# Scratch destination of the final-norm squares on the Scalar engine, in the hybrid conv/MLA/MoE trunk

A Trainium2 kernel in raw Bass, reviewed for correctness before it was run.

## The reference

~~~python
import jax, jax.numpy as jnp
from jax import lax
import numpy as np
D_MODEL = 1024
BATCH = 1
SEQ = 256
DEPTH = 2
CHUNK = 64
Q_BLOCK = 128
CONV_WIDTH = 1024
CONV_GROUPS = 16
CONV_K = 3
MLA_HEADS = 16
QK_NOPE = 64
QK_ROPE = 32
V_DIM = 64
Q_LORA = 256
KV_LORA = 128
ROPE_THETA = 10000.0
N_BRANCH = 2
D_FF_DENSE = 2816
N_EXPERTS = 8
TOP_K = 2
D_FF_EXPERT = 1792
N_DENSE = (DEPTH + 1) // 2
N_MOE = DEPTH // 2
EPS = 1e-6
IN_SIZES = (CONV_WIDTH, CONV_WIDTH, CONV_WIDTH, Q_LORA, KV_LORA + QK_ROPE, N_BRANCH * D_MODEL)
IN_COLS = sum(IN_SIZES)
kernel_name = "hybrid_shortconv_mla_moe_trunk"
def rmsnorm(x, g):
    xf = x.astype(jnp.float32)
    inv = lax.rsqrt(jnp.mean(xf * xf, axis=-1, keepdims=True) + EPS)
    return (xf * inv).astype(x.dtype) * g
def rope_tables(positions):
    inv_freq = ROPE_THETA ** (-jnp.arange(0, QK_ROPE, 2, dtype=jnp.float32) / QK_ROPE)
    ang = positions.astype(jnp.float32)[..., None] * inv_freq
    return jnp.cos(ang), jnp.sin(ang)
def apply_rope(t, cos, sin):
    t1, t2 = jnp.split(t, 2, axis=-1)
    cos = cos.astype(t.dtype)
    sin = sin.astype(t.dtype)
    return jnp.concatenate([t1 * cos - t2 * sin, t1 * sin + t2 * cos], axis=-1)
def short_conv_mixer(gate_b, gate_c, u, conv_w, w_out):
    z = gate_c * u
    z = lax.conv_general_dilated(
        z, conv_w.astype(z.dtype), window_strides=(1,), padding=[(CONV_K - 1, 0)],
        dimension_numbers=("NWC", "WIO", "NWC"), feature_group_count=CONV_WIDTH)
    return (gate_b * z) @ w_out
def chunk_causal_attention(q_nope, q_rope, k_nope, k_rope, v):
    B, S, H, _ = q_nope.shape
    n_blk = S // Q_BLOCK
    scale = (QK_NOPE + QK_ROPE) ** -0.5
    k_chunk = jnp.arange(S) // CHUNK
    def to_blocks(t):
        return jnp.moveaxis(t.reshape((B, n_blk, Q_BLOCK) + t.shape[2:]), 1, 0)
    def one_block(args):
        blk, qn, qr = args
        s = (jnp.einsum("bqhd,bkhd->bhqk", qn, k_nope).astype(jnp.float32)
             + jnp.einsum("bqhr,bkr->bhqk", qr, k_rope).astype(jnp.float32)) * scale
        q_chunk = (blk * Q_BLOCK + jnp.arange(Q_BLOCK)) // CHUNK
        mask = k_chunk[None, :] <= q_chunk[:, None]
        s = jnp.where(mask[None, None], s, -jnp.inf)
        p = jax.nn.softmax(s, axis=-1).astype(v.dtype)
        return jnp.einsum("bhqk,bkhd->bqhd", p, v)
    o = lax.map(one_block, (jnp.arange(n_blk), to_blocks(q_nope), to_blocks(q_rope)))
    return jnp.moveaxis(o, 0, 1).reshape(B, S, H, V_DIM)
def mla_mixer(c_q, c_kv_full, cos, sin, g_q, g_kv, w_uq, w_ukv, w_o):
    B, S, _ = c_q.shape
    c_q = rmsnorm(c_q, g_q)
    q = (c_q @ w_uq).reshape(B, S, MLA_HEADS, QK_NOPE + QK_ROPE)
    q_nope = q[..., :QK_NOPE]
    q_rope = apply_rope(q[..., QK_NOPE:], cos[:, :, None, :], sin[:, :, None, :])
    c_kv = rmsnorm(c_kv_full[..., :KV_LORA], g_kv)
    k_rope = apply_rope(c_kv_full[..., KV_LORA:], cos, sin)
    kv = (c_kv @ w_ukv).reshape(B, S, MLA_HEADS, QK_NOPE + V_DIM)
    k_nope = kv[..., :QK_NOPE]
    v = kv[..., QK_NOPE:]
    o = chunk_causal_attention(q_nope, q_rope, k_nope, k_rope, v)
    return o.reshape(B, S, MLA_HEADS * V_DIM) @ w_o
def swiglu(t, w_gate, w_up, w_down):
    return (jax.nn.silu(t @ w_gate) * (t @ w_up)) @ w_down
def moe_swiglu(x, w_router, w_gate, w_up, w_down):
    B, S, D = x.shape
    t = x.reshape(B * S, D)
    logits = (t @ w_router).astype(jnp.float32)
    top_vals, top_idx = lax.top_k(logits, TOP_K)
    top_w = jax.nn.softmax(top_vals, axis=-1)
    gates = jnp.sum(jax.nn.one_hot(top_idx, N_EXPERTS, dtype=jnp.float32) * top_w[..., None], axis=1)
    out = jnp.zeros_like(t)
    for e in range(N_EXPERTS):
        out = out + gates[:, e:e + 1].astype(t.dtype) * swiglu(t, w_gate[e], w_up[e], w_down[e])
    return out.reshape(B, S, D)
def setup_inputs(seed: int = 0) -> dict:
    key = jax.random.key(seed)
    ks = jax.random.split(key, 32)
    def nrm(k, shape, fan_in):
        return jax.random.normal(k, shape, jnp.float32) * (fan_in ** -0.5)
    def gain(k, shape):
        return 1.0 + 0.05 * jax.random.normal(k, shape, jnp.float32)
    x = jax.random.normal(ks[0], (BATCH, SEQ, D_MODEL), jnp.float32)
    offset = jax.random.randint(ks[1], (BATCH,), 0, 64, dtype=jnp.int32) * CHUNK
    positions = offset[:, None] + jnp.arange(SEQ, dtype=jnp.int32)[None, :]
    H = MLA_HEADS
    return {
        "x": x,
        "positions": positions,
        "norm_mix": gain(ks[2], (DEPTH, D_MODEL)),
        "w_in": nrm(ks[3], (DEPTH, D_MODEL, IN_COLS), D_MODEL),
        "b_gate": 0.02 * jax.random.normal(ks[4], (DEPTH, N_BRANCH * D_MODEL), jnp.float32),
        "conv_w": nrm(ks[5], (DEPTH, CONV_K, 1, CONV_WIDTH), CONV_K),
        "w_conv_out": nrm(ks[6], (DEPTH, CONV_WIDTH, D_MODEL), CONV_WIDTH),
        "norm_q": gain(ks[7], (DEPTH, Q_LORA)),
        "norm_kv": gain(ks[8], (DEPTH, KV_LORA)),
        "w_uq": nrm(ks[9], (DEPTH, Q_LORA, H * (QK_NOPE + QK_ROPE)), Q_LORA),
        "w_ukv": nrm(ks[10], (DEPTH, KV_LORA, H * (QK_NOPE + V_DIM)), KV_LORA),
        "w_attn_out": nrm(ks[11], (DEPTH, H * V_DIM, D_MODEL), H * V_DIM),
        "w_mix_out": nrm(ks[12], (DEPTH, D_MODEL, D_MODEL), D_MODEL),
        "norm_ffn": gain(ks[13], (DEPTH, D_MODEL)),
        "dense_w_gate": nrm(ks[14], (N_DENSE, D_MODEL, D_FF_DENSE), D_MODEL),
        "dense_w_up": nrm(ks[15], (N_DENSE, D_MODEL, D_FF_DENSE), D_MODEL),
        "dense_w_down": nrm(ks[16], (N_DENSE, D_FF_DENSE, D_MODEL), D_FF_DENSE),
        "router_w": nrm(ks[17], (N_MOE, D_MODEL, N_EXPERTS), D_MODEL),
        "moe_w_gate": nrm(ks[18], (N_MOE, N_EXPERTS, D_MODEL, D_FF_EXPERT), D_MODEL),
        "moe_w_up": nrm(ks[19], (N_MOE, N_EXPERTS, D_MODEL, D_FF_EXPERT), D_MODEL),
        "moe_w_down": nrm(ks[20], (N_MOE, N_EXPERTS, D_FF_EXPERT, D_MODEL), D_FF_EXPERT),
        "norm_final": gain(ks[21], (D_MODEL,)),
    }
def reference(x, positions, norm_mix, w_in, b_gate, conv_w, w_conv_out, norm_q, norm_kv,
              w_uq, w_ukv, w_attn_out, w_mix_out, norm_ffn, dense_w_gate, dense_w_up,
              dense_w_down, router_w, moe_w_gate, moe_w_up, moe_w_down, norm_final):
    cos, sin = rope_tables(positions)
    split_at = [int(v) for v in np.cumsum(IN_SIZES)[:-1]]
    h = x
    for layer in range(DEPTH):
        xn = rmsnorm(h, norm_mix[layer])
        proj = xn @ w_in[layer]
        gate_b, gate_c, u, c_q, c_kv_full, gate_logits = jnp.split(proj, split_at, axis=-1)
        y_a = short_conv_mixer(gate_b, gate_c, u, conv_w[layer], w_conv_out[layer])
        y_b = mla_mixer(c_q, c_kv_full, cos, sin, norm_q[layer], norm_kv[layer],
                        w_uq[layer], w_ukv[layer], w_attn_out[layer])
        g_a, g_b = jnp.split(jax.nn.sigmoid(gate_logits + b_gate[layer]), N_BRANCH, axis=-1)
        h = h + (g_a * y_a + g_b * y_b) @ w_mix_out[layer]
        xn = rmsnorm(h, norm_ffn[layer])
        i = layer // 2
        if layer % 2 == 0:
            f = swiglu(xn, dense_w_gate[i], dense_w_up[i], dense_w_down[i])
        else:
            f = moe_swiglu(xn, router_w[i], moe_w_gate[i], moe_w_up[i], moe_w_down[i])
        h = h + f
    return rmsnorm(h, norm_final)
_drawn_inputs = setup_inputs
def setup_inputs(seed=0):
    import zlib
    import numpy as np
    out = dict(_drawn_inputs(seed))
    spreads = {}
    factors = {'norm_q': 2.828, 'norm_kv': 3.466}
    for name, (base, spread) in spreads.items():
        noise = np.random.default_rng([zlib.crc32(name.encode()), seed]).standard_normal(out[name].shape)
        drawn = base * np.exp(spread * noise) if base else spread * noise
        out[name] = __import__('jax').numpy.asarray(drawn.astype(out[name].dtype))
    for name, factor in factors.items():
        out[name] = (out[name] * factor).astype(out[name].dtype)
    return out
~~~

## The kernel before

This version failed with a data race:

~~~text
RaceCondition: Single-core race (core 0)
WRITE(sg_buf_85) without proper synchronization with prior op WRITE(sg_buf_85) which is Activation instruction #824, but this WRITE is only synchronized with Activation instructions through #822.
Prior Instruction I-7057 : ACT Activation wait:S[back_made]>=13 out=[dt.float32@sg_buf_85_set:[[896, 128], [1, 512]], dt.float32@small_66_set+36:[[64, 128], [1, 1]]] in=[dt.float32@bank4_set:[[512, 128], [1, 512]], 0, 1, 0] func=ActivationFunctionType.Square  update:S[squared]++1
Current Instruction I-7059 : ACT Activation wait:S[back_made]>=14 out=[dt.float32@sg_buf_85_set:[[896, 128], [1, 512]], dt.float32@small_66_set+38:[[64, 128], [1, 1]]] in=[dt.float32@bank6_set:[[512, 128], [1, 512]], 0, 1, 0] func=ActivationFunctionType.Square  update:S[squared]++1
~~~

Parts that the change does not touch are left out, as marked.

~~~python
from contextlib import ExitStack
import concourse.bass as bass
import numpy as np
from concourse import mybir
F32 = mybir.dt.float32
F32R = mybir.dt.float32r
I32 = mybir.dt.int32
U32 = mybir.dt.uint32
ACT = mybir.ActivationFunctionType
ALU = mybir.AluOpType
AX = mybir.AxisListType.X
ds = bass.ds
P = 128
D = 1024
KC = D // P
S = 256
NT = S // P
DEPTH = 2
CHUNK = 64
CONV_K = 3
HEADS, NOPE, ROPE, VD = 16, 64, 32, 64
QK = NOPE + ROPE
RH = ROPE // 2
Q_LORA, KV_LORA = 256, 128
LAT = Q_LORA + KV_LORA + ROPE
LC = (Q_LORA + KV_LORA) // P
F_DENSE, F_EXPERT, EXPERTS = 2816, 1792, 8
EPS = 1e-6
THETA = 10000.0
SCALE = float(QK) ** -0.5
MASKED = -1e30
NB = 512
HB = 256
HC = HB // P
SLOT = 2048
G_CHUNKS = ((0, 3), (3, 3), (6, 2))
COL_B, COL_C, COL_U, COL_LAT, COL_G = 0, D, 2 * D, 3 * D, 3 * D + LAT
BLK_LAT, BLK_CU, BLK_B, BLK_GATE0, BLK_UQ, BLK_UKV, BLK_CONV, BLK_GATE, BLK_CONV1, BLK_ATT, BLK_MIX, MIXER = (
    0, 1, 5, 7, 8, 9, 10, 11, 14, 15, 17, 19)
DENSE = F_DENSE // HB
MIX = (0, MIXER + DENSE)
FFN = (MIXER, 2 * MIXER + DENSE)
SLAB_SIZES = tuple(n * NB for _, n in G_CHUNKS)
LAT_SIZES = tuple(n * LAT for _, n in G_CHUNKS)
UQ_SIZES = (2 * NB,) * 3
UKV_SIZES = (2 * NB, NB, NB)
FFN_SIZES = (SLOT,) * 3
# ... lines 48 to 60 left out
GRANULE_AHEAD = {6 * g + s: (BLK_GATE + g + 1, j) for g in range(2) for s, j in ((2, 0), (4, 1), (6, 2))}
# ... lines 62 to 64 left out
GATE_BLK = (BLK_GATE0, BLK_GATE, BLK_GATE + 1, BLK_GATE + 2)
GATE_PAIR = (PAIR_GATE0, PAIR_GATE, PAIR_GATE + 1, PAIR_GATE + 2)
GATE_SLOTS = 6
HALF = F_EXPERT // 2
HN, HK = HALF // 2, HALF // P
FIRST_KEY = 4096.0
GU_N = 2 * KC
STEPS = 2 * EXPERTS
ROUNDS = 2
RAW_SLOTS, W_SLOTS, SLOT_W = 12, 6, 1024
GRANULES = [(r, k, n) for r in range(ROUNDS) for k in range(STEPS + 1) for n in range(GU_N + HK)
            if (k < STEPS if n < GU_N else k > 0)]
SEQ = {g: i for i, g in enumerate(GRANULES)}
PER_ROUND = len(GRANULES) // ROUNDS
def granule_width(n):
    return HALF if n < GU_N else D
PAIRS_E = EXPERTS // 2
SMALL = P // 2
# ... lines 83 to 86 left out
SPLITS = []
for i in range(0, len(GRANULES), 2):
    SPLITS += [(i, 2)] if granule_width(GRANULES[i][2]) == granule_width(GRANULES[i + 1][2]) else [(i, 1), (i + 1, 1)]
SPLIT_OF = {i + x: m for m, (i, n) in enumerate(SPLITS) for x in range(n)}
def slot_history(slots):
    return [i - slots if i >= slots else None for i in range(len(GRANULES))]
RAW_BEFORE, W_BEFORE = slot_history(RAW_SLOTS), slot_history(W_SLOTS)
BETWEEN = {(STEPS - 1, 20): ("hidden", STEPS - 1, 0)}
# ... lines 95 to 107 left out
BETWEEN_ORDER = [BETWEEN[at] for at in sorted(BETWEEN)]
TURN = {what: i for i, what in enumerate(BETWEEN_ORDER)}
def build_trunk(nc, x, positions, norm_mix, w_in, b_gate, conv_w, w_conv_out, norm_q, norm_kv, w_uq, w_ukv,
# ... lines 111 to 113 left out
    with ctx:
# ... lines 115 to 128 left out
        def sem(name):
            return ctx.enter_context(nc.semaphore(name))
# ... lines 131 to 141 left out
        COL_LAT_GAIN, COL_NORM = DEPTH * CONV_K * KC, DEPTH * (CONV_K * KC + LC)
        NCOL = COL_NORM + 2 * DEPTH * KC
# ... lines 144 to 154 left out
        gain0 = small[:, 52:52 + KC]
        part_sq = small[:, 36:40].rearrange("p (t u) -> p t u", u=2)
        row_sum = small[:, 24:26]
        row_inv = (small[:, 26:28], small[:, 32:34])
        lat_scale = small[:, 28:32]
        mixed, y_hi, y_lo = regions(
            [("mixed", [P, NT, D])],
            [("y_hi", [P, D], F32R), ("y_lo", [P, D], F32R)])
        gates, xn_hi, xn_lo, _, hg = regions(
            [("gates", [P, NT, 2 * D])],
            [("xn_hi", [P, NT, D], F32R), ("xn_lo", [P, NT, D], F32R)],
            [("hg_pad", [P, NT, D]), ("hg", [P, NT, D])])
        xs, lT_hi, lT_lo, y1_hi, y1_lo = regions(
            [("xs", [P, NT, D])],
            [("lT_hi", [P, LC, S], F32R), ("lT_lo", [P, LC, S], F32R)],
            [("y1_hi", [P, D], F32R), ("y1_lo", [P, D], F32R)])
        (proj, zT, q, k, v, sg_buf, hid_buf, hT_hi_buf, hT_lo_buf, rt, gain, sel, selT, slot_no, token_slot, chosen, tri, ones, tri_r, ones_r, counts, flag, iota_i, shift, key, key_base, top, order, rank_of, moved, slot_sorted, gate_sorted, slot_gate, ang, turns, rowc, row0, pos_i, posf, freq) = regions(
            [("proj", [P, 3, NT, D]), ("zT", [P, KC, S])],
            [("q", [P, NT, HEADS * QK]), ("k", [P, NT, HEADS * QK]), ("v", [P, NT, HEADS * VD])],
            [("sg_buf", [P, HALF]), ("hid_buf", [P, HALF]),
             ("hT_hi_buf", [P, HALF], F32R), ("hT_lo_buf", [P, HALF], F32R),
             ("rt", [P, NT, 11, EXPERTS]),
# ... lines 177 to 184 left out
            [("ang", [P, 4, NT, RH]), ("turns", [P, 4, NT, RH]), ("rowc", [NCOL, P]), ("row0", [KC, P]),
             ("pos_i", [P, NT], I32), ("posf", [P, NT]), ("freq", [P, RH])])
        sg, hid = (b[:, 0:NT * HB].rearrange("p (t n) -> p t n", n=HB) for b in (sg_buf, hid_buf))
        hT_hi, hT_lo = (b[:, 0:HC * S].rearrange("p (c s) -> p c s", s=S) for b in (hT_hi_buf, hT_lo_buf))
        hT_last_hi, hT_last_lo = selT[:, 0, :, :], selT[:, 1, :, :]
# ... lines 190 to 202 left out
        bank = [ctx.enter_context(nc.psum_tensor(f"bank{i}", [P, NB], F32)) for i in range(8)]
        B_QK, B_S, B_PT, B_O = 4, 5, 6, 7
        B_T = 4
        B_LAT, B_LT = 4, 6
# ... lines 207 to 235 left out
        logits_made, lmax_made, lexp_made, rw_scaled, hT_act, hT_dve, ones_made, angle_made, sines_made = (sem(n) for n in (
            "logits_made", "lmax_made", "lexp_made", "rw_scaled", "hT_act", "hT_dve", "ones_made", "angle_made", "sines_made"))
        weighed, squared, var_made, order_made, gates_made, gate_tr, gate_in, e_fold_made, e_folded = (sem(n) for n in (
            "weighed", "squared", "var_made", "order_made", "gates_made", "gate_tr", "gate_in", "e_fold_made", "e_folded"))
        down_made, dve_link, pool_link, stored = (sem(n) for n in ("down_made", "dve_link", "pool_link", "stored"))
        B_GU, B_HT = 4, 6
        B_X, B_Y, B_GATE, B_UP = (2, 3), (0, 1), (4, 5), (6, 7)
        B_XHI, B_XLO = (4, 5, 6, 7), (2, 3, 0, 1)
        B_BACK = (4, 5, 6, 7)
        BACK_ORDER = (0, 2, 1, 3)
        OUTS = 1 + PAIRS
# ... lines 247 to 266 left out
        FIRST = [(c, j, c - c0) for j, (c0, n) in enumerate(G_CHUNKS) for c in range(c0, c0 + n)]
        LAST_OF = {c0 + n - 1: j for j, (c0, n) in enumerate(G_CHUNKS)}
# ... lines 269 to 321 left out
        def _(sp):
# ... lines 323 to 359 left out
            for L in range(DEPTH):
                B = MIX[L]
# ... lines 362 to 480 left out
        def _(act):
# ... lines 482 to 491 left out
            def square_tile(N):
                wait_residual(act, N)
                act.activation(xs[:, 0, :], h[:, 0, :], ACT.Square, accum_out=sq_sum[:, 0:1]).then_inc(sq_act, 1)
            def transposed_hi(use, dst, banks=range(4)):
                for n in banks:
# ... lines 497 to 511 left out
            def mixer(L):
                B = MIX[L]
# ... lines 514 to 531 left out
                for t in range(NT):
                    act.wait_ge((out_made, used[2])[t], (OUTS * L + 1, MIX[L] + BLK_LAT + 1)[t])
                    for n, (a, b) in enumerate(((0, Q_LORA), (Q_LORA, Q_LORA + KV_LORA))):
                        act.activation(mixed[:, t, a:b], bank[B_LAT + t][:, a:b], ACT.Square, scale=rstd[2 * L][:, t:t + 1],
                                       accum_out=lat_sq[:, 2 * n + t:2 * n + t + 1]).then_inc(lat_squared, 1)
                for t in range(NT):
                    act.activation(mixed[:, t, LAT - ROPE:LAT], bank[B_LAT + t][:, LAT - ROPE:LAT], ACT.Copy,
# ... lines 539 to 586 left out
                for n in range(HEADS + 3):
# ... lines 588 to 592 left out
                    if 1 <= n <= HEADS:
# ... lines 594 to 597 left out
                        act.activation(p_buf[:, 0:P], s_buf[:, 0:P], ACT.Exp, bias=neg_max[:, 0:1],
                                       accum_out=row_sum[:, 0:1]).then_inc(p_made, 1)
                        act.activation(p_buf[:, P:3 * P], s_buf[:, P:3 * P], ACT.Exp, bias=neg_max[:, 1:2],
                                       accum_out=row_sum[:, 1:2]).then_inc(p_made, 1)
                    if 2 <= n <= HEADS + 1:
                        act.wait_ge(p_tr, HEADS * L + n - 1)
# ... lines 604 to 615 left out
                    wait_read(act, L, GATE_PAIR[3], t)
                    act.activation(gates[:, t, :], gates[:, t, :], ACT.Sigmoid).then_inc(gate_made, 1)
                    hi(B + BLK_ATT, t + 1, SLAB_SIZES[t + 1], B)
                his(L, BLK_ATT + 1)
                hi(B + BLK_MIX, 0, SLAB_SIZES[0], B)
                transposed_hi(4 * L + 2, bT_hi, (0, 1))
                for j in (1, 2):
                    hi(B + BLK_MIX, j, SLAB_SIZES[j], B)
                transposed_hi(4 * L + 2, bT_hi, (2, 3))
                his(L, BLK_MIX + 1)
                if L == 0:
                    hi(B + MIXER, 0, SLOT, FFN[0])
                    residual_hi(1, 3, (0,))
                    hi(B + MIXER, 1, SLOT, FFN[0])
                    residual_hi(1, 3, (1,))
                else:
                    expert_hi(0)
                    residual_copies((0, 1))
                    expert_hi(2)
                    square_tile(3)
                    residual_copies((2,))
                    expert_hi(4)
            def residual_copies(banks):
                for n in banks:
                    act.wait_ge(tr_made, 28 + n + 1)
                    act.activation(hT[:, 2 * n:2 * n + 2, :], bank[B_T + n][:, :].rearrange("p (c s) -> p c s", s=S),
                                   ACT.Copy).then_inc(hT_act, 1)
            def expert_hi(first):
                for m in sorted({SPLIT_OF[first], SPLIT_OF[first + 1]}):
                    i, n = SPLITS[m]
                    for x in range(i, i + n):
                        act.wait_ge(e_raw_in[x % RAW_SLOTS], 16 * (x // RAW_SLOTS + 1))
                    if W_BEFORE[i] is None:
                        act.wait_ge(used[i // 2], MIX[1] + BLK_MIX + 2)
                    else:
                        act.wait_ge(e_used, W_BEFORE[i + n - 1] + 1)
                    act.activation(split_of(hi_slot, m), raw_of(i, n), ACT.Copy).then_inc(e_hi_made, 1)
            def silu(F, fb):
                for t in range(NT):
                    act.wait_ge((gu_made, used[1])[t], (fb + 1, F + 1)[t])
                    act.activation(sg[:, t, :], bank[B_GU + t][:, 0:HB], ACT.Silu,
                                   scale=rstd[1][:, t:t + 1]).then_inc(silu_made, 1)
            def hidden_hi(fb, dst=hT_hi):
                act.wait_ge(hid_tr, fb + 1)
                act.activation(dst[:, :, :], bank[B_HT][:, :].rearrange("p (c s) -> p c s", s=S), ACT.Copy).then_inc(hT_hi_made, 1)
            def ffn_step(F, fb, first, ahead):
                hi(F - 1, 2, SLOT, first, True)
                hidden_hi(fb - 1)
                if ahead:
                    hi(F + 1, 0, SLOT, first, True)
                    silu(F, fb)
                    hi(F + 1, 1, SLOT, first, True)
            act.dma_start(rowc[0:COL_LAT_GAIN, :], conv_w.rearrange("l k o (c p) -> (l k o c) p", p=P)).then_inc(rows_in, 16)
            r = COL_LAT_GAIN
            for part in (norm_q, norm_kv, norm_mix, norm_ffn):
                n = DEPTH * part.shape[1] // P
                act.dma_start(rowc[r:r + n, :], part.rearrange("l (c p) -> (l c) p", p=P)).then_inc(rows_in, 16)
                r += n
            act.wait_ge(ident_made, 1)
            act.activation(neg_max[:, 0:1], ident[:, 0:1], ACT.Copy)
            mixer(0)
            square_tile(1)
            F = FFN[0]
            hi(F + 1, 0, SLOT, F, True)
            act.wait_ge(rstd_made, 2)
            silu(F, 0)
            hi(F + 1, 1, SLOT, F, True)
            with act.Fori(1, DENSE - 1) as i:
                ffn_step(F + i, i, F, True)
            ffn_step(F + DENSE - 1, DENSE - 1, F, False)
            hi(F + DENSE - 1, 2, SLOT, F, True)
            silu(F + DENSE - 1, DENSE - 1)
            hi(MIX[1], 0, LAT_SIZES[0], MIX[1])
            hidden_hi(DENSE - 1, hT_last_hi)
            hi(MIX[1], 1, LAT_SIZES[1], MIX[1])
            mixer(1)
            act.wait_ge(rstd_made, 4)
            for t in range(NT):
                act.wait_ge(weighed, 2 + t + 1)
                act.activation(xn_hi[:, t, :], hg[:, t, :], ACT.Copy, scale=rstd[3][:, t:t + 1]).then_inc(xn_hi_made, 1)
            act.wait_ge(lmax_made, 1)
            for t in range(NT):
                act.activation(rt[:, t, 5, 0:1], rt[:, t, 4, 0:1], ACT.Exp, scale=rstd[3][:, t:t + 1]).then_inc(lexp_made, 1)
            def tokens_of(b):
                return bank[b][:, 0:3 * P].rearrange("p (c s) -> p c s", c=2)
            def pair_hi(r, p, q, b):
                act.wait_ge(x_hi_tr, 4 * (PAIRS_E * r + p) + q + 1)
                act.activation(xT[p % 2][:, 2 * q:2 * q + 2, 0:P + SMALL], tokens_of(b), ACT.Copy).then_inc(x_hi_in, 1)
            def pair_lo(r, p, q, b):
                act.wait_ge(x_lo_tr, 4 * (PAIRS_E * r + p) + q + 1)
                dst = xT[p % 2][:, 2 * q:2 * q + 2, :]
                act.activation(dst[:, :, P + SMALL:2 * P], tokens_of(b)[:, :, P:P + SMALL], ACT.Copy)
                act.activation(dst[:, :, 2 * P:3 * P], tokens_of(b)[:, :, 0:P], ACT.Copy).then_inc(x_lo_in, 1)
            def sel_transposed(r, p, b):
                act.wait_ge(selT_tr, PAIRS_E * r + p + 1)
                act.activation(selT[:, p % 2, :, :], bank[b][:, :].rearrange("p (x s) -> p x s", s=S), ACT.Copy).then_inc(selT_in, 1)
            def slot_gates(r, p, b):
                act.wait_ge(gate_tr, PAIRS_E * r + p + 1)
                act.activation(slot_gate[:, p % 2, :], bank[b][:, 0:2], ACT.Copy).then_inc(gate_in, 1)
            def fold_low(r, k, banks, part):
                s = small_steps(r, k)
                act.wait_ge(e_used, SEQ[r, k, (KC, GU_N)[part] - 1] + 1)
                if 2 * s + part:
                    act.wait_ge(e_folded, 2 * s + part)
                for u in range(2):
                    act.activation(fold[:, u * HN:(u + 1) * HN], bank[banks[u]][:, 0:HN], ACT.Copy).then_inc(e_fold_made, 1)
            def expert_silu(r, k, rows):
                if is_small(k):
                    act.wait_ge(e_folded, 2 * small_steps(r, k) + 1)
                else:
                    act.wait_ge(e_used, SEQ[r, k, KC - 1] + 1)
                if r or k:
                    act.wait_ge(e_hid_made, 2 * (STEPS * r + k))
                for u in range(2):
                    act.activation(sg_buf[0:rows, u * HN:(u + 1) * HN], bank[B_GATE[u]][0:rows, 0:HN], ACT.Silu).then_inc(e_silu_made, 1)
            def hidden_hi_half(r, k, q, b):
                act.wait_ge(e_hid_tr, 2 * (STEPS * r + k) + q + 1)
                if is_small(k):
                    act.activation(hT_small[k % 2][:, :, 0, :], bank[b][:, 0:HK * SMALL].rearrange("p (c s) -> p c s", s=SMALL),
                                   ACT.Copy).then_inc(e_hT_hi_made, 2)
                else:
                    c0, c1 = ((0, 4), (4, HK))[q]
                    act.activation(hT_hi_buf[:, c0 * P:c1 * P], bank[b][:, 0:(c1 - c0) * P], ACT.Copy).then_inc(e_hT_hi_made, 1)
            def output_hi(r, e):
                act.wait_ge(e_used, SEQ[r, 2 * e + 2, GU_N + HK - 1] + 1)
                act.wait_ge(gate_in, PAIRS_E * r + e // 2 + 1)
                for u in range(2):
                    act.activation(y_of[e % 2][0][:, u * NB:(u + 1) * NB], bank[B_Y[u]][:, :], ACT.Copy,
                                   scale=slot_gate[:, e // 2 % 2, e % 2:e % 2 + 1]).then_inc(y_hi_made, 1)
            def experts(r):
                for q, b in enumerate(B_XHI):
                    pair_hi(r, 0, q, b)
                if r:
                    for i in range(PER_ROUND, PER_ROUND + W_SLOTS, 2):
                        expert_hi(i)
                def between(k, n):
                    if (k, n) in BETWEEN:
                        what = BETWEEN[k, n]
                        kind, m, q = what
                        b = B_X[TURN[what] % 2]
                        if kind == "hidden":
                            hidden_hi_half(r, m, q, b)
                        elif kind == "tokens_hi":
                            pair_hi(r, m, q, b)
                        elif kind == "tokens_lo":
                            pair_lo(r, m, q, b)
                        elif kind == "sel":
                            sel_transposed(r, m, b)
                        elif kind == "gate":
                            slot_gates(r, m, b)
                for i in range(PER_ROUND * r, PER_ROUND * (r + 1)):
                    _, k, n = GRANULES[i]
                    if i % 2 and i + W_SLOTS < PER_ROUND * (r + 1):
                        expert_hi(i - 1 + W_SLOTS)
                    if k < STEPS and is_small(k):
                        if n == KC:
                            fold_low(r, k, B_GATE, 0)
                        elif n == KC + 3:
                            expert_silu(r, k, SMALL)
                        elif n == GU_N:
                            fold_low(r, k, B_UP, 1)
                    elif n == KC:
                        expert_silu(r, k, P)
                    between(k, n)
                    if n == GU_N + HK - 1 and k % 2 == 0:
                        output_hi(r, k // 2 - 1)
            experts(0)
            second_round(act, experts, lambda: act.wait_ge(back_made, 8 * PAIRS_E))
            for i, n in enumerate(BACK_ORDER):
                act.wait_ge(back_made, 4 * (PAIRS_E - 1) + i + 1)
                act.activation(sg_buf[:, 0:NB], bank[B_BACK[n]][:, :], ACT.Square, accum_out=part_sq[:, n // 2, n % 2:n % 2 + 1]).then_inc(squared, 1)
        @block.vector
        def _(dve):
            links = [0]
            def link(*ins):
                for i in ins:
                    links[0] += 1
                    i.then_inc(dve_link, 1)
                dve.wait_ge(dve_link, links[0])
            def lo(b, j, n):
                s = weight_slot(b, j)
                dve.wait_ge(hi_made[j], b + 1)
                dve.tensor_tensor(w_lo[:, s, 0:n], raw[:, b % 2, j, 0:n], w_hi[:, s, 0:n].bitcast(F32),
                                  ALU.subtract).then_inc(lo_made[j], 1)
            def los(L, b):
                for j in range(3 if b < MIXER else 2):
                    lo(MIX[L] + b, j, mixer_sizes(b)[j])
            def square_tile(N):
                wait_residual(dve, N)
                dve.tensor_tensor_reduce(out=xs[:, 1, :], in0=h[:, 1, :], in1=h[:, 1, :], scale=1.0, scalar=0.0,
                                         op0=ALU.mult, op1=ALU.add, accum_out=sq_sum[:, 1:2]).then_inc(sq_dve, 1)
            def final_norm():
                dve.wait_ge(squared, 4)
                link(dve.tensor_tensor(var, part_sq[:, :, 0], part_sq[:, :, 1], ALU.add))
                dve.tensor_scalar(var, var, 1.0 / D, EPS, ALU.mult, ALU.add).then_inc(var_made, 1)
                dve.wait_ge(rstd_made, 5)
                dve.wait_ge(gain_in, 32)
                for q, b in enumerate(B_BACK):
                    t, part = q // 2, slice(q % 2 * NB, (q % 2 + 1) * NB)
                    dve.scalar_tensor_tensor(out=xs[:, t, part], in0=bank[b][:, :], scalar=rstd[4][:, t:t + 1], in1=gain[:, part],
                                             op0=ALU.mult, op1=ALU.mult).then_inc(xs_made, 1)
            def transposed_lo(use, dst, dst_hi, banks=range(4)):
                for n in banks:
                    dve.wait_ge(tr_hi, 4 * use + n + 1)
                    dve.tensor_tensor(dst[:, 2 * n:2 * n + 2, :], bank[B_T + n][:, :].rearrange("p (c s) -> p c s", s=S),
                                      dst_hi[:, 2 * n:2 * n + 2, :].bitcast(F32), ALU.subtract).then_inc(tr_lo, 1)
            def residual_lo(N, use, halves=(), banks=()):
                for n in banks or (n for u in halves for n in (2 * u, 2 * u + 1)):
                    dve.wait_ge(tr_hi, 4 * use + n + 1)
                    for x in range(2):
                        last = dve.scalar_tensor_tensor(out=aT_lo[:, 2 * n + x, :], in0=bank[B_T + n][:, x * S:(x + 1) * S],
                                                        scalar=norm_gain_col(N, 2 * n + x),
                                                        in1=aT_hi[:, 2 * n + x, :].bitcast(F32), op0=ALU.mult, op1=ALU.subtract)
                    last.then_inc(tr_lo, 1)
            def heads_of(t, d):
                return t.rearrange("p (h d) -> p h d", d=d)
            def rotary_table():
                dve.wait_ge(pos_in, 16 * NT)
                dve.wait_ge(consts_made, 1)
                link(dve.tensor_copy(posf[:, :], pos_i[:, :]))
                link(*[dve.tensor_scalar(turns[:, 0, t, :], freq[:, :], posf[:, t:t + 1], None, ALU.mult) for t in range(NT)])
                magic = 1.5 * 2.0 ** 23
                two_pi = 2.0 * np.pi
                part1 = float(np.float32(6.28125))
                part2 = float(np.floor((two_pi - part1) * 2.0 ** 20) / 2.0 ** 20)
                part3 = float(np.float32(two_pi - part1 - part2))
                link(dve.tensor_scalar(turns[:, 1], turns[:, 0], 1.0 / two_pi, magic, ALU.mult, ALU.add))
                link(dve.tensor_scalar(turns[:, 2], turns[:, 1], magic, None, ALU.subtract))
                for part in (part1, part2, part3):
                    link(dve.scalar_tensor_tensor(out=turns[:, 0], in0=turns[:, 2], scalar=-part, in1=turns[:, 0],
                                                  op0=ALU.mult, op1=ALU.add))
                link(dve.tensor_scalar(ang[:, 0], turns[:, 0], 3.1415925, -3.1415925, ALU.min, ALU.max))
                dve.tensor_scalar(ang[:, 1], ang[:, 0], 0.5, None, ALU.mult).then_inc(angle_made, 1)
                dve.wait_ge(sines_made, 1)
                dve.tensor_copy(sin[:, :, :], ang[:, 2])
                link(dve.tensor_tensor(turns[:, 3], ang[:, 3], ang[:, 3], ALU.mult))
                link(dve.tensor_scalar(cos[:, :, :], turns[:, 3], -2.0, 1.0, ALU.mult, ALU.add))
            def channel_constants():
                dve.wait_ge(cols_tr, 1)
                dve.tensor_copy(cols[:, :], bank[2][:, 0:NCOL]).then_inc(cols_made, 1)
            def add_down(t, u):
                dve.wait_ge((down_made, used[2])[u], (1, FFN[0] + DENSE)[u])
                part = h[:, t, u * NB:(u + 1) * NB]
                dve.tensor_tensor(part, part, bank[2 * t + u][:, :], ALU.add).then_inc(h_new, 1)
            def mixer(L):
                B = MIX[L]
                def add_bias(g):
                    for t in range(NT):
                        wait_out(dve, L, GATE_PAIR[g], t)
                        part = gates[:, t, g * NB:(g + 1) * NB]
                        dve.scalar_tensor_tensor(out=part, in0=bank[2 * (GATE_PAIR[g] % 2) + t][:, :], scalar=rstd[2 * L][:, t:t + 1],
                                                 in1=part, op0=ALU.mult, op1=ALU.add).then_inc(dve_out[t], 1)
                if L == 0:
                    dve.wait_ge(gain0_tr, 1)
                    dve.tensor_copy(gain0, bank[0][:, 0:KC]).then_inc(gain0_made, 1)
                    dve.wait_ge(gain0_made, 1)
                    in_row = 0
                    for n in range(4):
                        residual_lo(0, 0, banks=(n,))
                        for c, j, at_c in FIRST[2 * n:2 * n + 2]:
                            if c in LAST_OF:
                                dve.wait_ge(hi_made[j], 1)
                            else:
                                in_row += 1
                                dve.wait_ge(first_hi, in_row)
                            part = slice(at_c * LAT, (at_c + 1) * LAT)
                            dve.tensor_tensor(w_lo[:, j, part], raw[:, 0, j, part], w_hi[:, j, part].bitcast(F32),
                                              ALU.subtract).then_inc(lo_made[j] if c in LAST_OF else first_lo, 1)
                    square_tile(0)
                    channel_constants()
                    rotary_table()
                else:
                    residual_lo(2, 4, (0,))
                    for t in range(NT):
                        add_down(t, 1)
                    lo(B, 2, LAT_SIZES[2])
                    residual_lo(2, 4, (1,))
                    square_tile(2)
                los(L, BLK_CU)
                dve.wait_ge(lat_scaled, 6 * L + 2)
                k1, k2 = mixed[:, :, LAT - ROPE:LAT - RH], mixed[:, :, LAT - RH:LAT]
                kt = [rope_k[:, n, :, :] for n in range(4)]
                link(dve.tensor_tensor(kt[0], k1, cos[:, :, :], ALU.mult), dve.tensor_tensor(kt[1], k2, sin[:, :, :], ALU.mult),
                     dve.tensor_tensor(kt[2], k1, sin[:, :, :], ALU.mult), dve.tensor_tensor(kt[3], k2, cos[:, :, :], ALU.mult))
                link(dve.tensor_tensor(k_rope[:, :, 0:RH], kt[0], kt[1], ALU.subtract),
                     dve.tensor_tensor(k_rope[:, :, RH:], kt[2], kt[3], ALU.add))
                for p in range(6):
                    if p < 5:
                        los(L, BLK_CU + p + 1)
                    if p == 1:
                        for c in range(LC):
                            dve.wait_ge(lat_hi, LC * L + (2 if c < 2 else 3))
                            dve.scalar_tensor_tensor(out=lT_lo[:, c, :], in0=bank[B_LT + c // 2][:, c % 2 * S:(c % 2 + 1) * S],
                                                     scalar=latent_gain_col(L, c),
                                                     in1=lT_hi[:, c, :].bitcast(F32), op0=ALU.mult,
                                                     op1=ALU.subtract).then_inc(lat_lo, 1)
                    if p == 3:
                        for t in range(NT):
                            wait_read(dve, L, PAIR_B - 1, t)
                            dve.tensor_tensor(proj[:, 0, t, :], proj[:, 0, t, :], proj[:, 1, t, :], ALU.mult).then_inc(z_made, 1)
                    if p == 4:
                        dve.wait_ge(z_in, 4 * L + 4)
                        tap = [[tap_col(L, n, c) for c in range(KC)] for n in range(CONV_K)]
                        link(*[dve.tensor_scalar(acc[:, c, :], zT[:, c, :], tap[2][c], None, ALU.mult) for c in range(KC)])
                        for back in (1, 2):
                            link(*[dve.scalar_tensor_tensor(out=acc[:, c, back:], in0=zT[:, c, 0:S - back], scalar=tap[2 - back][c],
                                                            in1=acc[:, c, back:], op0=ALU.mult, op1=ALU.add) for c in range(KC)])
                            if back == 1:
                                lo(B + BLK_GATE0, 0, SLAB_SIZES[0])
                        for j in (1, 2):
                            lo(B + BLK_GATE0, j, SLAB_SIZES[j])
                lo(B + BLK_UQ, 0, UQ_SIZES[0])
                for n in range(4):
                    part = acc[:, 2 * n:2 * n + 2, :]
                    dve.wait_ge(b_tr, 4 * L + n + 1)
                    dve.tensor_tensor(part, part, bank[B_T + n][:, :].rearrange("p (c s) -> p c s", s=S), ALU.mult).then_inc(prod_made, 1)
                for n in range(4):
                    part = acc[:, 2 * n:2 * n + 2, :]
                    dve.wait_ge(prod_hi, 4 * L + n + 1)
                    dve.tensor_tensor(bT_lo[:, 2 * n:2 * n + 2, :], part, bT_hi[:, 2 * n:2 * n + 2, :].bitcast(F32),
                                      ALU.subtract).then_inc(prod_lo, 1)
                lo(B + BLK_UQ, 1, UQ_SIZES[1])
                dve.wait_ge(bias_in, 32 * (L + 1))
                add_bias(0)
                lo(B + BLK_UQ, 2, UQ_SIZES[2])
                for j in range(3):
                    lo(B + BLK_UKV, j, UKV_SIZES[j])
                for c in range(4):
                    wait_out(dve, L, PAIR_UKV + c, 0)
                    src = heads_of(bank[2 * ((PAIR_UKV + c) % 2)][:, :], NOPE + VD)
                    link(dve.tensor_copy(heads_of(k[:, 0, :], QK)[:, 4 * c:4 * c + 4, 0:NOPE], src[:, :, 0:NOPE]))
                    dve.tensor_copy(heads_of(v[:, 0, :], VD)[:, 4 * c:4 * c + 4, :], src[:, :, NOPE:]).then_inc(dve_out[0], 1)
                    if c == 2:
                        lo(B + BLK_CONV, 0, SLAB_SIZES[0])
                for j in (1, 2):
                    lo(B + BLK_CONV, j, SLAB_SIZES[j])
                for t in range(NT):
                    dve.tensor_copy(heads_of(k[:, t, :], QK)[:, :, NOPE:],
                                    k_rope[:, t, :].unsqueeze(1).to_broadcast([P, HEADS, ROPE])).then_inc(heads_ready, 1)
                    wait_read(dve, L, PAIR_UKV - 1, t)
                    q1, q2 = heads_of(q[:, t, :], QK)[:, :, NOPE:NOPE + RH], heads_of(q[:, t, :], QK)[:, :, NOPE + RH:]
# ... lines 957 to 1026 left out
                def weigh(u):
                    for t in range(NT):
                        wait_read(dve, L, PAIR_MIX + u, t)
                        part = slice(u * NB, (u + 1) * NB)
                        dve.tensor_tensor(hg[:, t, part], h[:, t, part], gain[:, part], ALU.mult).then_inc(weighed, 1)
                for j in (0, 1):
                    lo(B + BLK_MIX + 1, j, SLAB_SIZES[j])
# ... lines 1034 to 1091 left out
            F = FFN[0]
# ... lines 1093 to 1116 left out
            def split_tokens(t):
                dve.wait_ge(xn_hi_made, t + 1)
                dve.scalar_tensor_tensor(out=xn_lo[:, t, :], in0=hg[:, t, :], scalar=rstd[3][:, t:t + 1],
                                         in1=xn_hi[:, t, :].bitcast(F32), op0=ALU.mult, op1=ALU.subtract).then_inc(xn_lo_made, 1)
            dve.wait_ge(rstd_made, 4)
# ... lines 1122 to 1173 left out
            def expert_hidden(r, k, rows):
# ... lines 1175 to 1178 left out
                for u in range(2):
                    part = slice(u * HN, (u + 1) * HN)
                    dve.wait_ge(e_silu_made, 2 * (STEPS * r + k) + u + 1)
                    dve.tensor_tensor(hid_buf[0:rows, part], sg_buf[0:rows, part], bank[B_UP[u]][0:rows, 0:HN],
                                      ALU.mult).then_inc(e_hid_made, 1)
            def hidden_lo_half(r, k, q, b):
# ... lines 1185 to 1192 left out
            def experts(r):
                if r:
                    for q, b in enumerate(B_BACK):
                        dve.wait_ge(back_made, 4 * PAIRS_E)
                        dve.tensor_copy(h[:, q // 2, q % 2 * NB:(q % 2 + 1) * NB], bank[b][:, :]).then_inc(h_new, 1)
# ... lines 1198 to 1241 left out
        def _(pe):
# ... lines 1243 to 1488 left out
            F = FFN[0]
# ... lines 1490 to 1618 left out
            def experts(r):
# ... lines 1620 to 1652 left out
                for k in range(STEPS + 1):
                    for n in range(GU_N + HK):
# ... lines 1655 to 1659 left out
                        if k == STEPS and GU_N <= n < GU_N + 4:
                            q = n - GU_N
                            pe.wait_ge(h_new, 4 + 4 * (PAIRS_E * r + PAIRS_E - 1))
                            pe.matmul(bank[B_BACK[q]][:, :], ident[:, :], h[:, q // 2, q % 2 * NB:(q % 2 + 1) * NB], start=True, stop=False)
                            bring_back(r, PAIRS_E - 1, q, B_BACK[q], 0, False)
                        if k < STEPS and is_small(k):
                            if n == KC + 2:
# ... lines 1667 to 1670 left out
                for q in BACK_ORDER:
                    bring_back(r, PAIRS_E - 1, q, B_BACK[q], 1, False)
            experts(0)
            second_round(pe, experts)
_INS = ["x", "positions", "norm_mix", "w_in", "b_gate", "conv_w", "w_conv_out", "norm_q", "norm_kv", "w_uq", "w_ukv",
        "w_attn_out", "w_mix_out", "norm_ffn", "dense_w_gate", "dense_w_up", "dense_w_down", "router_w",
        "moe_w_gate", "moe_w_up", "moe_w_down", "norm_final"]
def kernel(**inputs):
# ... lines 1679 to 1684 left out
    for name in _INS:
        a = _np.ascontiguousarray(inputs[name])
        arrays[f"in_{name}"] = a
        args.append(nc.dram_tensor(f"in_{name}", a.shape, _mybir.dt.from_np(a.dtype), kind="ExternalInput").ap())
    args.append(nc.dram_tensor("out_0", (1, S, D), F32, kind="ExternalOutput").ap())
# ... lines 1690 to 1693 left out
~~~

## The change

The final RMSNorm takes its sums of squares straight from the four PSUM banks that hold the finished residual, with one `ACT.Square` per bank and `accum_out` into `part_sq`. The elementwise squares are a by-product and need somewhere to land. Each of the four instructions now writes its own quarter of `hg`, a buffer whose tokens are spent by the end of the expert phase. The four squares therefore need no order among themselves and each can start as soon as its bank is complete.

~~~diff
--- before.py
+++ after.py
@@ -782,9 +782,9 @@
             experts(0)
             second_round(act, experts, lambda: act.wait_ge(back_made, 8 * PAIRS_E))
             for i, n in enumerate(BACK_ORDER):
                 act.wait_ge(back_made, 4 * (PAIRS_E - 1) + i + 1)
-                act.activation(sg_buf[:, 0:NB], bank[B_BACK[n]][:, :], ACT.Square, accum_out=part_sq[:, n // 2, n % 2:n % 2 + 1]).then_inc(squared, 1)
+                act.activation(hg[:, n // 2, n % 2 * NB:(n % 2 + 1) * NB], bank[B_BACK[n]][:, :], ACT.Square, accum_out=part_sq[:, n // 2, n % 2:n % 2 + 1]).then_inc(squared, 1)
         @block.vector
         def _(dve):
             links = [0]
             def link(*ins):
~~~

## The check

The check is the build for the chip, then a run in the instruction-level simulator with its race detector on. The run must end, and the outputs must be finite and agree with the reference within bounds. The ways it can end:

A. it passes
B. a data race: two accesses to the same memory (SBUF, PSUM or DRAM) that nothing orders, a PSUM bank conflict among them
C. a semaphore race: a wait that different increments can meet, or an increment or clear that is not ordered with a wait and can change what the wait sees
D. deadlock or hang: instructions wait on each other for ever, whether the build finds the cycle, the simulator stops, or the run times out
E. NaN or inf turns up in an output or on the way
F. wrong values: finite, but they differ from the reference by more than the check allows
G. a read of memory that was never written or still holds another tile's data, or an access out of bounds
H. the build refuses the kernel: no space, an operand or instruction that the hardware rules do not allow, or a check of the builder such as low-precision accumulation
I. the chip stops the program with an error

## The review, before the run

**Reported race.** All four squares used to write `sg_buf[:, 0:NB]`, and each waits only on `back_made`, a PE counter. PE does not wait for the preceding square, so nothing ordered two consecutive writes. The new destination is `hg[:, n // 2, n % 2 * NB:(n % 2 + 1) * NB]`. Over `BACK_ORDER = (0, 2, 1, 3)` this gives (0, 0:512), (1, 0:512), (0, 512:1024) and (1, 512:1024). They are pairwise disjoint and cover `[P, 2, 1024]` exactly. The `accum_out` columns are 36, 38, 37 and 39 of `small`, also disjoint.

**What else lives in those bytes.** `hg` follows `hg_pad`, so it fills the second half of the region. That is the second half of `gates` and exactly `xn_lo`. Each earlier use must be ordered before the squares.
- `gates` belongs to the mixers. It is finished before `weigh` writes `hg` in layer 1.
- ACT reads `hg` to make `xn_hi`. `split_tokens` waits for `xn_hi_made` and then overwrites `hg` as `xn_lo`.
- PE reads `xn_lo` when it gathers expert tokens. This is the main risk, since the squares destroy it. The gathers of round 0 feed `tokens_lo` of pairs 0 to 3. They precede, in PE program order, the last `bring_back`, whose increments take `back_made` to 13 through 16. Waiting for 13 therefore covers every gather, and with it the DVE writes that PE waited for.
- The second round gathers again from `xn_lo`. The squares come after `second_round(act, experts, lambda: act.wait_ge(back_made, 8 * PAIRS_E))`. If that round runs, ACT first waits for 32; if not, nobody reads `xn_lo` again. No gather for round 1 is visible in round 0, because `pair_hi(r, 0, ...)` sits inside `experts(r)`.

**Counts.** Pairs 0 to 2 give 12 increments of `back_made`, and the last pair gives one per bank in `BACK_ORDER`. The wait `4 * (PAIRS_E - 1) + i + 1` thus names the matching bank. The earlier failure report shows waits for 13 and 14 being met, with banks 4 and 6 as inputs. `squared` gets four increments and DVE waits for all four, so the order in which they land does not matter.

**PSUM.** ACT reads bank n while PE may still be writing another bank. DVE reads banks 4 to 7 only after `squared` is 4 and `rstd_made` is 5, so no two engines share a bank.

**Later code that the earlier stop had hidden.** `final_norm` adds the two halves of `part_sq` under a `link`, then scales, then waits for `rstd_made` 5 and `gain_in` 32.
- It writes `xs`, which overlays `y1_hi` and `y1_lo`. PE reads these in the last `bring_back`. The chain PE → `back_made` 16 → ACT → `squared` 4 → DVE orders that reuse.
- The rstd producer, the gain reload and the output stores are not shown. Of these, the rstd producer and the output stores deserve the least trust, because the earlier run stopped before finishing them.

**`h` added on PE.** The identity matmul waits for `h_new` at 4 + 12 = 16, which is four `add_down` increments plus three pairs. In round 1 the wait is 32, which is 16 + 4 copies + 12. Both match.

**Shapes and dtype.** `hg` is F32, and the slice is `[P, 512]`, the same as the bank. `hg` is in scope and already used by ACT. The destination is SBUF, so no PSUM write rule applies.

**Numerics.** The squares in `hg` are never read. The sums come from the accumulator and are unchanged. `part_sq[:, t, u]` and `rstd[4][:, t]` agree with `t = q // 2` in the final loop. No new uninitialised read appears.

**Least trust.** First the unseen tail after `var_made`, then any unseen reader of `xn_lo` on Pool or a DMA queue. No shown line suggests such a reader.

Chances: A 0.83, B 0.08, C 0.01, D 0.02, E 0.01, F 0.03, G 0.01, H 0.01, I 0.00.

Forecast: A

## The result

The version passed the check. It also gave the right result on a Trainium2 chip.

## Why

The failing run decides what was wrong before. It named two `ACT.Square` instructions, with waits `back_made` >= 13 and >= 14 and inputs bank 4 and bank 6, both writing `sg_buf` columns 0 to 511. Each waits on a PE counter, and nothing shown makes PE wait for the preceding square. The second write was therefore not ordered after the first. The new version passed the same check, so the destination was enough to remove the fault.

**The four destinations are disjoint.** `BACK_ORDER` is (0, 2, 1, 3), and the slice is `hg[:, n // 2, n % 2 * NB:(n % 2 + 1) * NB]`. It gives (0, 0:512), (1, 0:512), (0, 512:1024) and (1, 512:1024). A slice such as `hg[:, n // 2, 0:NB]` would have made n = 1 write where n = 0 wrote, and would likely have brought back the same report one trip later (not run). The accumulator columns `part_sq[:, n // 2, n % 2:n % 2 + 1]` are also disjoint. The report shows offsets 36 and 38 for the first two.

**The scratch is dead.** By its `regions` entry, `hg` covers the same bytes as `xn_lo`. ACT reads `hg` to make `xn_hi`, then `split_tokens` waits on `xn_hi_made` and writes `xn_lo` over it. PE later reads `xn_lo` to gather tokens, in lines left out. On ACT, `pair_lo` waits on `x_lo_tr`, and later in the same program order come the squares, each behind `act.wait_ge(back_made, 4 * (PAIRS_E - 1) + i + 1)`. The Trainium skill, "TensorE: Matmul & The Clock Gate", says that matmuls complete in program order. A count from a late matmul therefore covers earlier ones.

**The second round.** The squares stand after `second_round(act, experts, lambda: act.wait_ge(back_made, 8 * PAIRS_E))`. As the call reads, ACT waits for 32 when that round runs, so a second round of gathers is over before `hg` is overwritten. Squares placed before this call would have destroyed `xn_lo` under those gathers (not run).

**`xs` would not have served as well.** It has the right shape, but it lies over `y1_hi` and `y1_lo`. At `back_made` 13 only the first bank of the last pair is complete, and the later `bring_back` calls still need the expert outputs. A square into `xs` could then have raced with PE reads (not run). `final_norm` may write `xs`, because it first does `dve.wait_ge(squared, 4)`, and the four squares lie behind counts 13 to 16.

**The numbers do not move.** Only the accumulator output is used. `final_norm` adds `part_sq[:, :, 0]` and `part_sq[:, :, 1]` after all four increments, so the order of completion does not matter.

**What is not settled.** The bodies of `second_round`, `bring_back` and the gathers are left out, so their order is read from the waits and from the pass. No run shown tried a scratch buffer other than `sg_buf` and `hg`, or an added wait on `squared`.

## On a chip

The version also gave the right result on a Trainium2 chip, which a simulator pass alone would not have shown. One thing a simulator pass leaves open is timing: here ACT reads one bank while PE may be filling another, which the Trainium skill, "PSUM — Partial Sum Buffer", measures as clean for different banks. One good chip run does not show that every possible timing is safe; for that the argument rests on the waits in the code.

## The review in hindsight

The forecast was right. The deciding step was to list the four slices over `BACK_ORDER` and then ask who else owns the bytes of `hg`. The review found that they are `xn_lo`, and it tied the reuse to `back_made` and to the call of `second_round`. It also noticed that `xs` lies over `y1_hi` and `y1_lo`, and it followed the chain through `squared` to the final writes.

One inference is weaker than it sounds: "No gather for round 1 is visible in round 0, because `pair_hi(r, 0, ...)` sits inside `experts(r)`." That line places the ACT consumer, not the PE gather. The firmer support is the position of the squares after `second_round` with its wait for 32, which the review quoted just before. The `x_lo_tr` waits inside `pair_lo` would have been a more direct support for the gathers than PE program order alone.

Its doubt about the tail after `var_made` was reasonable, because the earlier run had stopped at the second square. The pass closed it.

## What to carry to other kernels

When several instructions off TensorE write throwaway results, check that the scratch destinations are disjoint or that a wait or an explicit drain puts each write after the one before; in the failing run, two writes on one engine with waits only on another engine's counter were reported as a race. When the scratch moves to an aliased buffer, list every name that shares its bytes and find the waits that put the last earlier read and write through each of them before the new write. Count the waits for each path, an optional second round included.
